# A change to a kernel

A Trainium2 kernel in raw Bass for eight cores. Each change is traced through the code before it is run; then its result is given, and at the end why.

## The inputs

From the reference program:

~~~python
D_MODEL = 2048
BATCH = 1
SEQ = 512
DEPTH = 1
N_MEM = 256
HEAD_DIM = 128
GDN_HEADS = 8
SB_HEADS = 4
MEM_HEADS = 4
GDN_WIDTH = GDN_HEADS * HEAD_DIM
SB_WIDTH = SB_HEADS * HEAD_DIM
MEM_WIDTH = MEM_HEADS * HEAD_DIM
MIX_WIDTH = GDN_WIDTH + SB_WIDTH + MEM_WIDTH
IN_COLS = 4 * GDN_WIDTH + 2 * GDN_HEADS + 3 * SB_WIDTH + MEM_WIDTH
CONV_WIDTH = 4
GDN_CHUNK = 64
SB_BLOCK = 128
PEER_HEADS = 8
PEER_N_KEYS = 128
PEER_N_EXPERTS = PEER_N_KEYS * PEER_N_KEYS
PEER_TOPK = 16
PEER_D_HALF = 128
PEER_D_QUERY = 2 * PEER_D_HALF
PEER_TOKEN_BLOCK = 128
DEEPNORM_ALPHA = (2 * DEPTH) ** 0.25
DEEPNORM_BETA = (8 * DEPTH) ** -0.25
LN_EPS = 1e-5
RMS_EPS = 1e-6
kernel_name = 'hybrid_gdn_stickbreak_mem_peer_deepnorm'
_drawn_inputs = setup_inputs
def setup_inputs(seed: int = 0) -> dict:
    key = jax.random.key(seed)
    ks = jax.random.split(key, 32)
    f32 = jnp.float32
    L = DEPTH
    def nrm(k, shape, scale):
        return jax.random.normal(k, shape, f32) * scale
    def gain(k, shape):
        return 1.0 + 0.02 * jax.random.normal(k, shape, f32)
    def bias(k, shape):
        return 0.02 * jax.random.normal(k, shape, f32)
    dt = jnp.exp(jax.random.uniform(ks[6], (L, GDN_HEADS), f32, math.log(1e-3), math.log(1e-1)))
    return {
        'x': nrm(ks[0], (BATCH, SEQ, D_MODEL), 1.0),
        'mem': nrm(ks[1], (BATCH, N_MEM, D_MODEL), 1.0),
        'ln_emb_w': gain(ks[2], (D_MODEL,)),
        'ln_emb_b': bias(ks[3], (D_MODEL,)),
        'w_in': nrm(ks[4], (L, D_MODEL, IN_COLS), D_MODEL ** -0.5),
        'conv_w': nrm(ks[5], (L, CONV_WIDTH, 3 * GDN_WIDTH), CONV_WIDTH ** -0.5),
        'a_log': jnp.log(jax.random.uniform(ks[7], (L, GDN_HEADS), f32, 1.0, 16.0)),
        'dt_bias': dt + jnp.log(-jnp.expm1(-dt)),
        'gdn_norm_w': gain(ks[8], (L, HEAD_DIM)),
        'sb_norm_w': gain(ks[9], (L, SB_WIDTH)),
        'mem_norm_w': gain(ks[10], (L, MEM_WIDTH)),
        'ln_mem_w': gain(ks[11], (L, D_MODEL)),
        'ln_mem_b': bias(ks[12], (L, D_MODEL)),
        'w_mem_kv': nrm(ks[13], (L, D_MODEL, 2 * MEM_WIDTH), D_MODEL ** -0.5),
        'w_out': nrm(ks[14], (L, MIX_WIDTH, D_MODEL), MIX_WIDTH ** -0.5 * DEEPNORM_BETA),
        'ln1_w': gain(ks[15], (L, D_MODEL)),
        'ln1_b': bias(ks[16], (L, D_MODEL)),
        'peer_wq': nrm(ks[17], (L, D_MODEL, PEER_HEADS * PEER_D_QUERY), D_MODEL ** -0.5),
        'peer_keys1': nrm(ks[18], (L, PEER_N_KEYS, PEER_D_HALF), PEER_D_HALF ** -0.5),
        'peer_keys2': nrm(ks[19], (L, PEER_N_KEYS, PEER_D_HALF), PEER_D_HALF ** -0.5),
        'peer_u': nrm(ks[20], (L, PEER_N_EXPERTS, D_MODEL), D_MODEL ** -0.5),
        'peer_v': nrm(ks[21], (L, PEER_N_EXPERTS, D_MODEL), DEEPNORM_BETA),
        'ln2_w': gain(ks[22], (L, D_MODEL)),
        'ln2_b': bias(ks[23], (L, D_MODEL)),
    }
def setup_inputs(seed=0):
    import zlib
    import numpy as np
    out = dict(_drawn_inputs(seed))
    spreads = {}
    factors = {'gdn_norm_w': 3.017,
     'sb_norm_w': 3.048,
     'mem_norm_w': 2.969,
     'ln2_w': 2.826,
     'ln2_b': 2.879}
    for name, (base, spread) in spreads.items():
        noise = np.random.default_rng([zlib.crc32(name.encode()), seed]).standard_normal(out[name].shape)
        drawn = base * np.exp(spread * noise) if base else spread * noise
        out[name] = __import__('jax').numpy.asarray(drawn.astype(out[name].dtype))
    for name, factor in factors.items():
        out[name] = (out[name] * factor).astype(out[name].dtype)
    return out
~~~

## The kernel

This version passes the check below. Parts that the changes do not touch are left out, as marked.

~~~python
from contextlib import ExitStack, contextmanager
import numpy as np
import concourse.bass as bass
from concourse import mybir
F32 = mybir.dt.float32
F32R = mybir.dt.float32r
U32 = mybir.dt.uint32
ALU = mybir.AluOpType
ACT = mybir.ActivationFunctionType
AX_X = mybir.AxisListType.X
CORES = 8
P = 128
T = 512
OWN = T // CORES
# ... lines 15 to 17 left out
D = 2048
KD = D // P
M = 256
MB = M // P
GH, SH, MH = 8, 4, 4
HEADS = GH + SH + MH
# ... lines 24 to 26 left out
PH, KEYS, TOPK = 8, 128, 16
EXPERTS = KEYS * KEYS
HALVES = P // OWN
PICKS = TOPK // HALVES
STEPS = PH * PICKS
UNIT = 2048
COLS = 512
DB = D // COLS
KQ = UNIT // COLS
LN_EPS, RMS_EPS = 1e-5, 1e-6
ALPHA = 2.0 ** 0.25
SCALE = float(P) ** -0.5
# ... lines 39 to 45 stand in the diff
U_SQ, U_MQ, U_SK, U_SV = range(4)
U_Q, U_K, U_V, U_Z = range(4)
UNITS_MEM, UNITS_ATT, UNITS_GDN, UNITS_OUT, UNITS_Q = 2 * MH, 4 * SH, 4 * GH, DB * HEADS // KQ, 2 * PH
EARLY_HEADS = [*range(GH, HEADS), *range(GH - 1)]
# ... lines 50 to 56 stand in the diff
Q0 = OUT0 + UNITS_OUT
IS_SPLIT = [True] * UNITS_MEM + [u in (U_SK, U_SV) for _ in range(SH) for u in range(4)]
IS_SPLIT += [u in (U_K, U_V) for _ in range(GH) for u in range(4)]
# ... lines 60 to 72 stand in the diff
AHEAD = 31
FILLS = [[6] + [5] * 16 + [5] * 2 + [4] + [3, 4, 3, 4, 3, 4, 3] + [2, 2]] * (GH - 2)
FILLS += [[6] + [5] * 16 + [5] * 2 + [2] + [1] * 7 + [1, 0], [3] + [2] * 2 + [4, 5] * 7 + [4] * 2 + [4] + [3] * 7 + [0]]
SHARED, SHARE = range(2, UNITS_MEM), 1408
PLAIN_START = 6
def over_blocks(tile):
    return tile.unsqueeze(1).to_broadcast([P, TB, tile.shape[-1]])
def over_columns(col):
    return col.unsqueeze(2).to_broadcast([P, TB, P])
def blocks(tile):
    return tile.rearrange("p (b n) -> p b n", b=TB)
def twice(tile):
    return tile.unsqueeze(1).to_broadcast([P, HALVES, OWN])
class Chain:
    def __init__(self, eng, sem):
        self.eng, self.sem, self.n = eng, sem, 0
    def mark(self, ins):
        self.n += 1
        ins.then_inc(self.sem, 1)
    def wait(self):
        self.eng.wait_ge(self.sem, self.n)
# ... lines 94 to 99 left out
        ctx.semaphores = []
# ... lines 101 to 103 left out
def phase_semaphore(nc, ctx, name):
    ctx.semaphores.append(nc.alloc_semaphore(name))
    return ctx.semaphores[-1]
class Core:
    def __init__(self, nc, ctx, dram):
        self.nc, self.dram = nc, dram
        def sb(name, shape, dt=F32):
# ... lines 111 to 116 stand in the diff
        self.tri_ge = sb("tri_ge", [P, P])
        self.half_neg = sb("half_neg", [P, TB + 1])
# ... lines 119 to 146 stand in the diff
        if c < GDN0:
            return self.dram["w_att"][c - ATT0]
        if c < OUT0:
            return self.dram["w_gdn"][c - GDN0]
# ... lines 151 to 162 stand in the diff
    def wait_loaded(self, eng, c):
# ... lines 164 to 178 stand in the diff
    def split_lo(self, eng, c):
        hi, lo = self.parts(c)
        eng.wait_ge(self.s_hi, ORDER[c] + 1)
        cols = slice(0, SHARE if c in SHARED else UNIT)
        eng.tensor_tensor(lo[:, cols], self.slot(c)[:, cols], hi[:, cols].bitcast(F32), ALU.subtract).then_inc(self.s_lo, PIECES)
    def split_piece(self, eng, c, i):
        hi, lo = self.parts(c)
        cols = slice(i * PIECE, (i + 1) * PIECE)
        if i == 0:
            eng.wait_ge(self.s_hi, ORDER[c] + 1)
        eng.tensor_tensor(lo[:, cols], self.slot(c)[:, cols], hi[:, cols].bitcast(F32), ALU.subtract).then_inc(self.s_lo, 1)
    def split_rest(self, eng, c):
        hi, lo = self.parts(c)
        eng.wait_ge(self.s_hi, ORDER[c] + 1)
        eng.tensor_tensor(lo[:, SHARE:], self.slot(c)[:, SHARE:], hi[:, SHARE:].bitcast(F32), ALU.subtract).then_inc(self.s_rest, 1)
    def wait_split(self, eng, c):
        eng.wait_ge(self.s_lo, PIECES * (ORDER[c] + 1))
        if c in SHARED:
            eng.wait_ge(self.s_rest, SHARED.index(c) + 1)
    def project_split(self, pe, out, c, hi, lo, part=(0, SPLIT_MM)):
        w_hi, w_lo = self.parts(c)
        for m in range(*part):
# ... lines 201 to 206 left out
            if m == SPLIT_MM - 1:
                mm.then_inc(self.s_split_used, 1)
    def project_plain(self, pe, out, c, x, part=(0, PLAIN_MM)):
        for k in range(*part):
# ... lines 211 to 213 left out
            if k == PLAIN_MM - 1:
                mm.then_inc(self.s_plain_used, 1)
def constants(core):
    nc = core.nc
    with phase(nc) as ctx:
# ... lines 219 to 221 left out
        def _(pool):
# ... lines 223 to 239 left out
class LayerNorm:
# ... lines 241 to 243 left out
        self.core, self.slots = core, slots
# ... lines 245 to 254 left out
    def variance(self, dve, chain, n, rows=P):
        m = n % self.slots
        chain.link(dve.bn_aggr(self.mean_var[0:rows, m, :], self.stats[0:rows, m, :, :]))
        dve.tensor_scalar(self.var[0:rows, m, :], self.mean_var[0:rows, m, 1:2], LN_EPS, None, ALU.add).then_inc(self.s_var, 1)
    def power(self, pool, n, rows=P):
        m = n % self.slots
        pool.wait_ge(self.s_var, n + 1)
        pool.tensor_tensor(self.rstd[0:rows, m, :], self.var[0:rows, m, :], self.core.half_neg[0:rows, 0:1], ALU.pow).then_inc(self.s_rstd, 1)
    def shift_of(self, dve, n, rows=P):
        m = n % self.slots
        dve.wait_ge(self.s_rstd, n + 1)
        dve.scalar_tensor_tensor(out=self.shift[0:rows, m, :], in0=self.mean_var[0:rows, m, 0:1], scalar=-1.0,
                                 in1=self.rstd[0:rows, m, :], op0=ALU.mult, op1=ALU.mult).then_inc(self.s_shift, 1)
    def scale(self, act, n, out, x, rows=P):
        m = n % self.slots
        act.wait_ge(self.s_shift, n + 1)
        act.activation(out, x, ACT.Identity, scale=self.rstd[0:rows, m, :], bias=self.shift[0:rows, m, :]).then_inc(self.s_scaled, 1)
    def center(self, dve, out, x, weight, rows=P):
        dve.scalar_tensor_tensor(out=out, in0=x, scalar=self.mean_var[0:rows, 0, 0:1], in1=weight,
                                 op0=ALU.subtract, op1=ALU.mult).then_inc(self.s_scaled, 1)
    def finish(self, dve, n, x, bias, signal, rows=P):
# ... lines 276 to 278 left out
    def weigh(self, eng, n, x, weight):
        eng.wait_ge(self.s_scaled, n + 1)
        eng.tensor_tensor(x, x, weight, ALU.mult).then_inc(self.s_weighed, 1)
    def add_bias(self, eng, n, x, bias, signal):
        eng.wait_ge(self.s_weighed, n + 1)
        eng.tensor_tensor(x, x, bias, ALU.add).then_inc(signal, 1)
def embed(core):
    nc, dram = core.nc, core.dram
    tiles = [("mem", b) for b in range(MB)] + [("x", b) for b in range(TB)]
    OWN_TILE = len(tiles) - 1
    SLOTS, BANKS = 3, 4
    with phase(nc) as ctx:
        def sb(name, shape, dt=F32):
            return ctx.enter_context(nc.sbuf_tensor(name, shape, dt))
        def sem(name):
            return phase_semaphore(nc, ctx, "embed_" + name)
        mem_hi, mem_lo = sb("mem_hi", [P, KD, M], F32R), sb("mem_lo", [P, KD, M], F32R)
        rows = [core.raw[:, EARLY, :], core.raw[:, EARLY + 3, :], core.h1[:, :]]
# ... lines 297 to 303 left out
        s_row, s_kept = [sem(f"rows_loaded{r}") for r in range(SLOTS)], sem("own_rows_kept")
        s_normed, s_turned, s_t_hi, s_t_lo = sem("rows_normed"), sem("rows_turned"), sem("turned_hi"), sem("turned_lo")
# ... lines 306 to 314 left out
        def _(sp):
            def load_rows(n):
                kind, b = tiles[n]
                sp.dma_start(row(n), dram[kind][b * P:(b + 1) * P, :]).then_inc(s_row[n % SLOTS], 16)
            def load_params(tile, name, signal):
                sp.dma_start(tile, dram[name].partition_broadcast(P)).then_inc(signal, 16)
            sp.dma_start(mem_weight_row, dram["ln_mem_w"].unsqueeze(0)).then_inc(s_mem_weight, 16)
# ... lines 322 to 324 left out
            sp.dma_start(real[:, :], dram["real_rows"]).then_inc(s_real, 16)
# ... lines 326 to 330 left out
            sp.wait_ge(s_normed, MB)
            load_params(bias, "ln_emb_b", s_bias)
            for n in range(SLOTS, len(tiles)):
                sp.wait_ge(s_turned, 4 * (n - SLOTS + 1))
# ... lines 335 to 346 left out
        def _(pool):
# ... lines 348 to 361 left out
        def _(pe):
# ... lines 363 to 391 left out
        def slots(n, q):
            kind, b = tiles[n]
            hi, lo = (core.act_hi, core.act_lo) if kind == "x" else (mem_hi, mem_lo)
            return [a[:, 4 * q:4 * q + 4, b * P:(b + 1) * P] for a in (hi, lo)]
        @block.scalar
        def _(act):
# ... lines 398 to 425 left out
        def _(dve):
# ... lines 427 to 433 left out
            def low_parts(n):
                for q in range(4):
                    u = 4 * n + q
                    dve.wait_ge(s_t_hi, u + 1)
                    hi, lo = slots(n, q)
# ... lines 439 to 477 left out
def attention(core):
    nc, dram = core.nc, core.dram
    bank = core.bank
    with phase(nc) as ctx:
        def sb(name, shape, dt=F32):
            return ctx.enter_context(nc.sbuf_tensor(name, shape, dt))
        def sem(name):
            return phase_semaphore(nc, ctx, "attention_" + name)
# ... lines 486 to 493 left out
        before, not_before = sb("before", [P, OWN]), sb("not_before", [P, OWN])
# ... lines 495 to 524 left out
        def _(sp):
# ... lines 526 to 531 left out
        def _(pe):
# ... lines 533 to 617 left out
        def _(act):
            act.preload_act_table_set("natural_log_exp_and_others")
            def copied(c, dst, src, signal, scale=1.0):
                act.wait_ge(core.s_split_used if IS_SPLIT[c] else core.s_plain_used, ORDER[c] + 1)
                act.activation(dst, src, ACT.Copy, scale=scale).then_inc(signal, 1)
            def take_turned(s):
                act.wait_ge(s_svt, s + 1)
                act.activation(svt[:, :, :], blocks(SVT_PS), ACT.Copy).then_inc(s_svt_sb, 1)
                act.wait_ge(s_probt, s + 1)
                act.activation(prob_t[:, :, :], PROBT_PS, ACT.Copy).then_inc(s_probt_sb, 1)
# ... lines 628 to 630 left out
            act.activation(wg_parts[:, :, 0, :], wg[:, :, :], ACT.Copy).then_inc(s_g_split, 1)
            for s in range(SH):
# ... lines 633 to 638 left out
                act.activation(z[:, :, :], Z_PS, ACT.Copy).then_inc(s_z_sb, 1)
# ... lines 640 to 644 left out
                act.activation(mvt[:, :, :], MVT_PS.rearrange("p (b n) -> p b n", b=MB), ACT.Copy).then_inc(s_mvt_sb, 1)
# ... lines 646 to 654 left out
        def _(dve):
            def norm(s):
# ... lines 657 to 667 left out
                dve.tensor_tensor(o[:, :, :], o[:, :, :], rstd[:, :].unsqueeze(2).to_broadcast([OWN, 2, P]), ALU.mult).then_inc(s_on, 1)
            def weigh(s):
                dve.wait_ge(s_turned, s + 1)
                for kind, head in ((MEM, GH + SH + s), (STICK, GH + s)):
                    hi, lo = core.o_parts[:, head, 0, :], core.o_parts[:, head, 1, :]
                    w = norm_w[:, 2 * s + kind:2 * s + kind + 1]
                    dve.tensor_scalar(hi, OT_PS[:, kind, :], w, None, ALU.mult).then_inc(s_ot, 1)
# ... lines 675 to 702 left out
        def _(pool):
# ... lines 704 to 707 left out
            pool.tensor_tensor(before[:, :], core.tri_le[:, P - OWN:P], core.ident[:, P - OWN:P], ALU.subtract).then_inc(s_const, 1)
            pool.wait_ge(s_const, 1)
            pool.tensor_scalar(not_before[:, :], before[:, :], 1e30, -1e30, ALU.mult, ALU.add).then_inc(s_const, 1)
            pool.wait_ge(s_const, 2)
            core.split_lo(pool, unit(0, U_SV))
            for s in range(SH):
# ... lines 714 to 716 left out
                pool.tensor_tensor(soft[:, LAST, :], soft[:, LAST, :], before[:, :], ALU.mult).then_inc(s_masked, 1)
# ... lines 718 to 722 left out
def delta_net(core):
    nc, dram = core.nc, core.dram
    bank = core.bank
    Q, K, V, Z = U_Q, U_K, U_V, U_Z
    with phase(nc) as ctx:
        def sb(name, shape, dt=F32):
            return ctx.enter_context(nc.sbuf_tensor(name, shape, dt))
        def sem(name):
            return phase_semaphore(nc, ctx, "delta_" + name)
# ... lines 732 to 762 left out
        s_conv, s_tanh, s_y = ([sem(f"{n}_{x}") for x in "qkvz"] for n in ("conv", "tanh", "silu"))
# ... lines 764 to 771 left out
        s_v_mm, s_v, s_s_mm, s_s = sem("v_new_mm"), sem("v_new_ready"), sem("state_mm"), sem("state_ready")
        s_o_mm, s_o, s_o_sq, s_ms, s_rstd, s_on, s_o_turned, s_ot = (
            sem("o_" + n) for n in ("mm", "scaled", "square_sums", "mean_squares", "rstd", "normed", "turned", "gated"))
        s_rows, s_mixed, s_partial = sem("own_rows_loaded"), sem("columns_mixed"), sem("partial_added")
        block = ctx.enter_context(nc.Block())
        def unit(h, u):
# ... lines 778 to 784 stand in the diff
        def kind(k):
            return gate_cols[:, :, k, :].rearrange("p h b -> p b h")
        def per_head(row):
            return row.unsqueeze(1).to_broadcast([P, TB, GH])
        def quarter(tile, n, half):
            return tile[0:P // 2, n * P + half * (P // 2):n * P + (half + 1) * (P // 2)]
        def quarters(tile, half):
            return tile[0:P // 2, :].rearrange("p (b a n) -> p b a n", b=TB, a=2)[:, :, half, :]
        y_k, y_v = y_kv[:, 0, :], y_kv[:, 1, :]
        in_own = slice(FIRST_OWN, T)
        PRE = {Q: pre_q[:, :], K: pre_kv[:, 0, :], V: pre_kv[:, 1, :], Z: pre_z[:, :]}
        Y = {Q: y_q[:, :], K: y_k, V: y_v, Z: y_z[:, :]}
# ... lines 797 to 800 left out
        def load_runs(eng, h):
            rows = dram["run_rows"].rearrange("(b h) p -> h b p", h=GH)[h]
            eng.dma_start(log_run[:, :].rearrange("p (b n) -> p b n", b=TB), rows.partition_broadcast(P)).then_inc(s_log_run, 16)
        @block.sync
        def _(sp):
            sp.dma_start(dt_bias[:, :], dram["dt_bias"].partition_broadcast(P)).then_inc(s_g_in, 16)
            sp.dma_start(a_log[:, :], dram["a_log"].partition_broadcast(P)).then_inc(s_g_in, 16)
            sp.dma_start(conv_w[:, :, :, :].rearrange("p h c k -> p (h c k)"), dram["conv_w"]).then_inc(s_params, 16)
            sp.dma_start(norm_w[:, :], dram["gdn_norm_w"]).then_inc(s_params, 16)
            sp.dma_start(core.h1[0:OWN, :], dram["h_kept"]).then_inc(s_rows, 16)
            sp.wait_ge(s_run_rows, 1)
# ... lines 812 to 823 stand in the diff
            def broadcast_betas(h):
                pe.wait_ge(s_beta_row, h + 1)
                pe.matmul(bank[:, 3, :], core.ones[:, :], beta_row[:, :, :], start=True, stop=True).then_inc(s_beta_b, 1)
            def turn_keys(h):
# ... lines 828 to 830 left out
                for n in range(TB):
                    mm = pe.transpose(chunk(bank[:, 6, :], n), chunk(y_k, n), core.ident[:, :])
# ... lines 833 to 836 left out
            def project(h, u, part=None):
                if part is None or part[0] == 0:
                    before = {Q: (V, h), K: (Z, h), V: (Q, h + 1), Z: (K, h + 1)}[u]
                    if before[1]:
                        pe.wait_ge(s_copied[before[0]], before[1])
# ... lines 842 to 854 left out
            def mix(n):
                b, term = MIX[n]
                d, i = divmod(b, len(EARLY_HEADS))
                c, place = OUT0 + b // KQ, b % KQ
# ... lines 859 to 873 left out
                if place == KQ - 1 and term != 0:
                    mm.then_inc(core.s_plain_used if term is None else core.s_split_used, 1)
# ... lines 876 to 890 left out
            def turn_outputs(h):
                pe.wait_ge(s_on, h + 1)
                pe.transpose(OT_PS, o[:, :], core.ident[0:OWN, 0:OWN]).then_inc(s_o_turned, 1)
            def turn(h):
                more = h + 1 < GH
                places = iter(FILLS[h])
# ... lines 897 to 943 left out
                for n in range(TB):
# ... lines 945 to 956 left out
                    pe.wait_ge(s_v, TB * h + n + 1)
# ... lines 958 to 979 left out
            flat = glog[:, :, :].rearrange("p b h -> p (b h)")
            pe.matmul(bank[0:TB * GH, 2, 0:P], flat, core.tri_le[:, :], start=True, stop=True).then_inc(s_g_sums, 1)
# ... lines 982 to 997 left out
        def _(act):
# ... lines 999 to 1085 left out
        def _(dve):
            chain = Chain(dve, s_chain)
            def conv(h, x, some):
                if some[0] == 0:
                    dve.wait_ge(s_copied[x], h + 1)
                for tap in some:
                    src, w = PRE[x][:, tap:tap + WIDE[x]], conv_w[:, h, x, tap:tap + 1]
                    if tap == 0:
                        ins = dve.tensor_scalar(Y[x], src, w, None, ALU.mult)
                    else:
                        ins = dve.scalar_tensor_tensor(out=Y[x], in0=src, scalar=w, in1=Y[x], op0=ALU.mult, op1=ALU.add)
# ... lines 1097 to 1137 left out
            def apply_gate(h):
# ... lines 1139 to 1142 left out
                else:
                    hi, lo = core.o_parts[:, h, 0, :], core.o_parts[:, h, 1, :]
# ... lines 1145 to 1154 left out
            def turn(h):
# ... lines 1156 to 1231 left out
                for n in range(TB):
                    dve.wait_ge(s_v_mm, TB * h + n + 1)
                    dve.tensor_copy(chunk(v_new, n), chunk(bank[:, 7, :], n)).then_inc(s_v, 1)
# ... lines 1235 to 1257 left out
            def add_partial(d):
# ... lines 1259 to 1262 left out
                else:
                    dve.wait_ge(core.s_split_used, ORDER[OUT0 + EARLY_BLOCKS // KQ - 1] + 1)
# ... lines 1265 to 1267 left out
            def link(ins):
                g_links[0] += 1
                ins.then_inc(s_g_dve, 1)
# ... lines 1271 to 1321 left out
        def _(pool):
# ... lines 1323 to 1362 left out
            power(GH - 1)
def project_queries(core, pe, h1_t, h, some):
    for k in some:
        i, j = divmod(k, KD // 2)
# ... lines 1367 to 1374 stand in the diff
    nc, dram, h1 = core.nc, core.dram, core.h1
    bank = core.bank
    with phase(nc) as ctx:
        def sb(name, shape, dt=F32):
            return ctx.enter_context(nc.sbuf_tensor(name, shape, dt))
        def sem(name):
            return phase_semaphore(nc, ctx, "mix_out_" + name)
        ln_w, ln_b = core.ln1_params()
        ln = LayerNorm(core, ctx, "ln1", 1)
        s_chain, s_mixed, s_normed = (sem(n) for n in ("dve_chain", "columns_mixed", "h1_normed"))
        s_turned, s_kept = sem("h1_turned"), sem("h1_t_copied")
        block = ctx.enter_context(nc.Block())
        QUARTER_KD = KD // DB
        last_unit = Q0 - 1
        def cols(tile, d):
            return tile[:, d * COLS:(d + 1) * COLS]
# ... lines 1391 to 1402 stand in the diff
            for d in range(DB):
                mm = pe.matmul(bank[:, OUT_BANK[d], :], core.o_last[:, :, :].rearrange("p a n -> p (a n)"),
                               cols(core.slot(last_unit), d), start=False, stop=True)
                mm.then_inc(s_mixed if d < DB - 1 else core.s_plain_used, 1)
            for d in range(DB):
                pe.wait_ge(s_normed, d + 1)
                for j in range(QUARTER_KD):
                    k = QUARTER_KD * d + j
                    mm = pe.transpose(bank[:, 4 + d, j * P:(j + 1) * P], h1[:, k * P:(k + 1) * P], core.ident[:, :])
# ... lines 1412 to 1415 left out
            pe.wait_ge(s_kept, DB)
            project_queries(core, pe, h1_t, 0, range(KD - QUARTER_KD, KD))
        @block.scalar
        def _(act):
            for d in range(DB):
                act.wait_ge(s_turned, d + 1)
                act.activation(h1_t[:, QUARTER_KD * d:QUARTER_KD * (d + 1), :],
                               bank[:, 4 + d, :].rearrange("p (k n) -> p k n", k=QUARTER_KD), ACT.Copy).then_inc(s_kept, 1)
        @block.vector
        def _(dve):
            chain = Chain(dve, s_chain)
            for d in range(DB):
                if d < DB - 1:
                    dve.wait_ge(s_mixed, d + 1)
                else:
                    dve.wait_ge(core.s_plain_used, ORDER[last_unit] + 1)
# ... lines 1432 to 1435 left out
            for some in (range(DB // 2), range(DB // 2, DB)):
                for d in some:
                    ln.center(dve, cols(h1, d), bank[:, OUT_BANK[d], :], cols(ln_w, d))
                dve.wait_ge(ln.s_rstd, 1)
                for d in some:
                    ln.finish(dve, d, cols(h1, d), cols(ln_b, d), s_normed)
        @block.gpsimd
        def _(pool):
            ln.power(pool, 0)
# ... lines 1445 to 1459 stand in the diff
        rank_i, rank = sb("rank_i", [P, 2, TOPK], U32), sb("rank", [P, 2, TOPK])
        hit, chosen = sb("hit", [P, 2, C]), sb("chosen", [P, 2, TOPK])
# ... lines 1462 to 1473 stand in the diff
        s_folded, s_normed, s_iota = sem("halves_folded"), sem("out_normed"), sem("iota_made")
# ... lines 1475 to 1486 stand in the diff
                sp.wait_ge(s_normed, d + 1)
                sp.dma_start(dram["out"][:, d * COLS:(d + 1) * COLS], cols(out_rows, d)).then_inc(core.s_out, 16)
            sp.wait_ge(core.s_out, 16 * DB)
        @block.tensor
# ... lines 1491 to 1547 stand in the diff
            def top16(x, spare, val, idx, n):
                for b in range(n):
                    chain.mark(dve.max(val[:, b, 0:8], x[:, b, :]))
                chain.wait()
                for b in range(n):
                    chain.mark(dve.max_index(idx[:, b, 0:8], val[:, b, 0:8], x[:, b, :]))
                    chain.mark(dve.match_replace(spare[:, b, :], val[:, b, 0:8], x[:, b, :], NEG))
                chain.wait()
                for b in range(n):
                    chain.mark(dve.max(val[:, b, 8:16], spare[:, b, :]))
                chain.wait()
                for b in range(n):
                    chain.mark(dve.max_index(idx[:, b, 8:16], val[:, b, 8:16], spare[:, b, :]))
                chain.wait()
# ... lines 1562 to 1569 stand in the diff
                dve.wait_ge(s_read, h + 1)
                top16(cand, cand_left, top, pos, 1)
                chain.mark(dve.tensor_scalar(rank_i[:, 0, :], pos[:, 0, :], 4, None, ALU.logical_shift_right))
                chain.mark(dve.tensor_scalar(rank_i[:, 1, :], pos[:, 0, :], TOPK - 1, None, ALU.bitwise_and))
                dve.tensor_tensor(gate[:, :], top[:, 0, :], top[:, 0, 0:1].to_broadcast([P, TOPK]), ALU.subtract).then_inc(s_shifted, 1)
                chain.wait()
                chain.link(dve.tensor_copy(rank[:, :, :], rank_i[:, :, :]))
                chain.link(dve.tensor_tensor(hits, rank[:, :, :].unsqueeze(3).to_broadcast(pair),
                                             iota[:, :].unsqueeze(1).unsqueeze(1).to_broadcast(pair), ALU.is_equal))
                chain.link(dve.tensor_tensor(hits, hits, best_f[:, :, :].unsqueeze(2).to_broadcast(pair), ALU.mult))
                chain.link(dve.tensor_reduce(chosen[:, :, :], hits, AX_X, ALU.add))
                here = slice(PICKS * h, PICKS * (h + 1))
                for half in range(HALVES):
                    rows, mine = slice(half * OWN, (half + 1) * OWN), slice(half * PICKS, (half + 1) * PICKS)
                    dve.scalar_tensor_tensor(out=expert[rows, here], in0=chosen[rows, 0, mine], scalar=float(KEYS), in1=chosen[rows, 1, mine],
                                             op0=ALU.mult, op1=ALU.add).then_inc(s_expert, 1)
                dve.wait_ge(s_exp, h + 1)
                chain.link(dve.reciprocal(inv[:, :], total[:, :]))
                for half in range(HALVES):
                    rows, mine = slice(half * OWN, (half + 1) * OWN), slice(half * PICKS, (half + 1) * PICKS)
# ... lines 1590 to 1596 stand in the diff
                here = slice(GROUP * g, GROUP * (g + 1))
                dve.wait_ge(s_gelu, g + 1)
                dve.wait_ge(s_gates, HALVES * (GROUP * g // PICKS + 1))
                dve.tensor_tensor(weights[:, here], dots[:, here], gates[:, here], ALU.mult).then_inc(s_weights, 1)
            def accumulate(e):
                dve.wait_ge(s_v[e % V_SLOTS], 16 * (e // V_SLOTS + 1))
# ... lines 1603 to 1609 stand in the diff
                    dot(i)
                if i >= LAG:
                    if (i - LAG) % GROUP == 0:
                        weigh((i - LAG) // GROUP)
                    accumulate(i - LAG)
# ... lines 1615 to 1619 left out
            dve.tensor_scalar(acc[:, :], h1[:, :], first_half[:, :], None, ALU.mult).then_inc(s_acc, 1)
            for h in range(PH):
# ... lines 1622 to 1625 left out
            for i in range(STEPS, STEPS + LAG):
                step(i)
            for d in range(DB):
# ... lines 1629 to 1633 left out
            for d in range(DB):
                ln.center(dve, cols(out_rows, d), bank[0:OWN, 4 + d, :], cols(ln_w, d), OWN)
            dve.wait_ge(ln.s_rstd, 1)
            for d in range(DB):
# ... lines 1638 to 1646 stand in the diff
                if i < STEPS:
                    if i % PICKS == 0:
# ... lines 1649 to 1660 stand in the diff
        core = Core(nc, ctx, dram)
        constants(core)
        with ExitStack() as act_ctx:
            core.open_activations(act_ctx)
            with ExitStack() as mem_ctx:
                core.open_memory(mem_ctx)
                embed(core)
# ... lines 1668 to 1674 stand in the diff
def kernel(**inputs):
    import concourse.bacc as bacc
    from concourse.bass_utils import run_bass_kernel_spmd
    a = {k: np.asarray(v) for k, v in inputs.items()}
    def by_column_block(w):
        n = w.shape[1] // P
        return w.reshape(KD, P, n, P).transpose(2, 1, 0, 3).reshape(n, P, UNIT)
    def by_head_block(w):
        w = w.reshape(HEADS, P, DB, COLS)
        early = w[EARLY_HEADS].transpose(2, 0, 1, 3).reshape(EARLY_BLOCKS // KQ, KQ, P, COLS)
        return np.concatenate([early.transpose(0, 2, 1, 3).reshape(-1, P, UNIT), w[GH - 1].reshape(1, P, UNIT)])
# ... lines 1686 to 1692 left out
    shared = {
# ... lines 1694 to 1701 left out
        "att_norm_w": np.stack([a["mem_norm_w"][0].reshape(MH, P), a["sb_norm_w"][0].reshape(SH, P)],
                               axis=1).reshape(MH + SH, P).T,
# ... lines 1704 to 1713 left out
    for core in range(CORES):
# ... lines 1715 to 1721 left out
    dram = {name[3:]: nc.dram_tensor(name, v.shape, F32, kind="ExternalInput").ap() for name, v in maps[0].items()}
    dram["h_kept"] = nc.dram_tensor("h_kept", (OWN, D), F32).ap()
    dram["run_rows"] = nc.dram_tensor("run_rows", (TB * GH, P), F32).ap()
    dram["out"] = nc.dram_tensor("out", (OWN, D), F32, kind="ExternalOutput").ap()
# ... lines 1726 to 1728 left out
~~~

## The check

Each version is built for the chip and then run in the instruction-level simulator with its race detector on. The run must end, and the outputs must be finite and agree with the reference within bounds. A version can fail by a data race, a semaphore race, a deadlock, NaN or inf, wrong values, a read of memory that it has not written, or a refusal by the build. The simulator fills memory that was never written with NaN and refuses most reads of bytes that still belong to an earlier tile. The race detector takes semaphore waits and drains, with what follows from them, as order. Queue order serves between TensorE's matmuls and transposes, except in the row-tile case below; on another engine it does not order a compute instruction's write after an earlier compute instruction's read, whatever the distance. It also counts as data races, when nothing orders them, two engines on one PSUM bank and 32-partition quadrant, reads included; two matmuls from different row tiles of one tiling mode into one bank and quadrant; and two Pool instructions in which different Q7 cores both read or both write the same 16 partitions, the cores being counted from each operand's start partition. A wait on an engine's compute instruction covers its earlier compute instructions. Most reads of SBUF or PSUM bytes last written under another tensor's name are refused, padding included.

## Change 1, to the kernel above

~~~diff
--- before.py
+++ after.py
@@ -39,7 +39,8 @@
 NEG = -3.0e38
 RAW = 6
 EARLY = RAW - 4
-LATE_RAW = 5
+HI_SLOT, LO_SLOT, PART_SLOT = RAW, RAW + 4, RAW + 8
+SLOTS = RAW + 12
 G_RUN, G_BETA_HALF, G_NEG_BETA, G_BETA_EXP, G_TO_END, G_TOTAL = range(6)
 G_KINDS = 6
 U_MK, U_MV = range(2)
@@ -50,7 +51,8 @@
 EARLY_BLOCKS = DB * len(EARLY_HEADS)
 GATES_BANK = 6
 OUT_BANK = (2, 3, 0, 1)
-QUERY_BANK, SCORE_BANK = OUT_BANK[0], (0, 3)
+QUERY_BANK = OUT_BANK[:2]
+SCORES = [(4, 0, 1), (5, 0, 2), (1, 0, 3), (6, 0, 5), (6, 1, 5), (7, 0, 7), (7, 1, 7), (0, 0, 8)]
 ATT0 = UNITS_MEM
 GDN0 = ATT0 + UNITS_ATT
 OUT0 = GDN0 + UNITS_GDN
@@ -60,13 +62,19 @@
 PLAIN_MIX = (1, 2)
 IS_SPLIT += [i not in PLAIN_MIX for i in range(UNITS_OUT - 1)] + [False] * (1 + UNITS_Q)
 UNITS = len(IS_SPLIT)
+MIX_SPLIT = [c for c in range(OUT0, Q0 - 1) if IS_SPLIT[c]]
 ORDER = [sum(x == IS_SPLIT[c] for x in IS_SPLIT[:c]) for c in range(UNITS)]
-SLOT = [c % (EARLY if c < UNITS_MEM else RAW) for c in range(Q0 + RAW)]
-SLOT += [RAW + n for n in range(LATE_RAW)]
-SLOT += [SLOT[c - RAW - LATE_RAW] for c in range(len(SLOT), UNITS)]
+SLOT = [c % (EARLY if c < UNITS_MEM else RAW) for c in range(OUT0 + RAW)]
+SLOT += [LO_SLOT + i for i in range(4)]
+SLOT += [SLOT[OUT0 + i] for i in range(UNITS_OUT - RAW - 4)]
+LATER = [SLOT[OUT0 + i] for i in range(RAW + 4, UNITS_OUT)]
+SLOT += [PART_SLOT + 2, PART_SLOT + 3] + [LO_SLOT + i for i in range(4)]
+SLOT += [LATER[0], LATER[1], HI_SLOT, LATER[2], HI_SLOT + 1, LATER[3], HI_SLOT + 2, LATER[4], HI_SLOT + 3, LATER[5]]
+LN1_SLOT = PART_SLOT
+assert len(SLOT) == UNITS
 EARLIER = [[b for b in range(c) if SLOT[b] == SLOT[c]] for c in range(UNITS)]
 SPLIT_MM, PLAIN_MM = 3 * KD, KD
-MIX_SLOTS = KD * T // UNIT
+HI_RING = 4
 MIX = [(b, term) for b in range(EARLY_BLOCKS) for term in (range(2) if IS_SPLIT[OUT0 + b // KQ] else (None,))]
 PIECES = 4
 PIECE = UNIT // PIECES
@@ -111,6 +119,9 @@
             return ctx.enter_context(nc.sbuf_tensor(name, shape, dt))
         def sem(name):
             return ctx.enter_context(nc.semaphore(name))
+        def over(name, other, shape, dt=F32, other_shape=None, other_dt=F32R):
+            place = -(-nc.sbuf_base // 32) * 32
+            return sb(name, shape, dt), nc.alloc_sbuf_tensor_at(other, other_shape or shape, other_dt, offset=place)
         self.ident = sb("ident", [P, P])
         self.ones = sb("ones", [P, P])
         self.tri_le = sb("tri_le", [P, P])
@@ -119,28 +130,29 @@
         self.both = sb("both", [P, P])
         self.o_last = sb("o_last", [P, HALVES, OWN])
         self.h1 = sb("h1", [P, D])
-        self.raw = sb("w_raw", [P, RAW, UNIT])
+        self.raw, self.mix_lo = over("w_raw", "w_lo_in_place", [P, RAW, UNIT])
         self.bank = ctx.enter_context(nc.psum_tensor("bank", [P, 8, 512], F32))
-        self.s_loaded = [sem(f"w_loaded{r}") for r in range(RAW + LATE_RAW)]
+        self.act_hi, self.act_hi_raw = over("act_hi", "act_hi_raw", [P, KD, T], F32R, [P, 4, UNIT], F32)
+        self.act_lo, self.act_lo_raw = over("act_lo", "act_lo_raw", [P, KD, T], F32R, [P, 4, UNIT], F32)
+        self.w_hi, self.w_hi_raw = over("w_hi", "w_hi_raw", [P, 2, UNIT], F32R, [P, 2, UNIT], F32)
+        self.w_lo, self.w_lo_raw = over("w_lo", "w_lo_raw", [P, 2, UNIT], F32R, [P, 2, UNIT], F32)
+        self.slots = [a[:, j, :] for a, n in ((self.raw, RAW), (self.act_hi_raw, 4), (self.act_lo_raw, 4), (self.w_hi_raw, 2), (self.w_lo_raw, 2))
+                      for j in range(n)]
+        self.s_loaded = [sem(f"w_loaded{r}") for r in range(SLOTS)]
         self.s_hi, self.s_lo, self.s_rest = sem("w_hi_done"), sem("w_lo_done"), sem("w_lo_rest_done")
         self.s_split_used, self.s_plain_used = sem("w_split_used"), sem("w_plain_used")
         self.s_ln1, self.s_out = sem("ln1_params_loaded"), sem("out_written")
     def open_activations(self, ctx):
         def sb(name, shape, dt=F32):
             return ctx.enter_context(self.nc.sbuf_tensor(name, shape, dt))
-        self.act_hi, self.act_lo = sb("act_hi", [P, KD, T], F32R), sb("act_lo", [P, KD, T], F32R)
         self.act_own = sb("act_own", [P, KD, PAD + OWN])
         self.o_parts = sb("o_parts", [P, HEADS, 2, OWN], F32R)
-        self.w_hi, self.w_lo = (sb(n, [P, 2, UNIT], F32R) for n in ("w_hi", "w_lo"))
     def open_memory(self, ctx):
         self.mk, self.mv = (ctx.enter_context(self.nc.sbuf_tensor(n, [P, MH, M], F32)) for n in ("mk", "mv"))
-    def open_late_slots(self, ctx):
-        self.late_raw = ctx.enter_context(self.nc.sbuf_tensor("late_raw", [P, LATE_RAW, UNIT], F32))
     def slot(self, c):
-        n = SLOT[c]
-        return self.raw[:, n, :] if n < RAW else self.late_raw[:, n - RAW, :]
+        return self.slots[SLOT[c]]
     def ln1_params(self):
-        return [self.slot(Q0 + 2 + i) for i in range(2)]
+        return [self.slots[LN1_SLOT + i] for i in range(2)]
     def source(self, c):
         if c < ATT0:
             return self.dram["w_mem_kv"][c]
@@ -151,12 +163,20 @@
         if c < Q0:
             return self.dram["w_out"][c - OUT0]
         return self.dram["peer_wq"][c - Q0]
+    def wait_used(self, eng, c):
+        eng.wait_ge(self.s_split_used if IS_SPLIT[c] else self.s_plain_used, ORDER[c] + 1)
     def wait_slot(self, sp, c):
-        before = EARLIER[c][-1:]
-        if before and IS_SPLIT[before[0]]:
+        before, n = EARLIER[c][-1:], SLOT[c]
+        if before and IS_SPLIT[before[0]] and before[0] <= OUT0:
             self.wait_split(sp, before[0])
         elif before:
-            sp.wait_ge(self.s_plain_used, ORDER[before[0]] + 1)
+            self.wait_used(sp, before[0])
+        elif n >= PART_SLOT:
+            self.wait_used(sp, OUT0)
+        elif n >= LO_SLOT:
+            sp.wait_ge(self.s_split_used, ORDER[OUT0])
+        elif n >= HI_SLOT:
+            self.wait_used(sp, MIX_SPLIT[len(MIX_SPLIT) - HI_RING + n - HI_SLOT])
     def load_unit(self, sp, c):
         self.wait_slot(sp, c)
         sp.dma_start(self.slot(c), self.source(c)).then_inc(self.s_loaded[SLOT[c]], 16)
@@ -164,15 +184,16 @@
         eng.wait_ge(self.s_loaded[SLOT[c]], 16 * (len(EARLIER[c]) + 1))
     def parts(self, c):
         if OUT0 < c < Q0:
-            j = (ORDER[c] - ORDER[OUT0] - 1) % MIX_SLOTS
-            flat = (a[:, :, :].rearrange("p k t -> p (k t)") for a in (self.act_hi, self.act_lo))
-            return [a[:, j * UNIT:(j + 1) * UNIT] for a in flat]
+            j, n = (ORDER[c] - ORDER[OUT0] - 1) % HI_RING, SLOT[c]
+            hi, lo = (a[:, :, :].rearrange("p k t -> p (k t)") for a in (self.act_hi, self.act_lo))
+            lo = self.mix_lo[:, n, :] if n < RAW else lo[:, (n - LO_SLOT) * UNIT:(n - LO_SLOT + 1) * UNIT]
+            return hi[:, j * UNIT:(j + 1) * UNIT], lo
         return self.w_hi[:, ORDER[c] % 2, :], self.w_lo[:, ORDER[c] % 2, :]
     def split_hi(self, act, c):
         n = ORDER[c]
         self.wait_loaded(act, c)
         if OUT0 < c < Q0:
-            act.wait_ge(self.s_split_used, max(ORDER[OUT0], n + 1 - MIX_SLOTS))
+            act.wait_ge(self.s_split_used, max(ORDER[OUT0], n + 1 - HI_RING))
         elif n >= 2:
             act.wait_ge(self.s_split_used, n - 1)
         act.activation(self.parts(c)[0], self.slot(c), ACT.Copy).then_inc(self.s_hi, 1)
@@ -778,7 +799,6 @@
             return GDN0 + 4 * h + u
         def later(h, u):
             return unit(h + 2, u) if h + 2 < GH else MIX_SPLIT[(K, V).index(u)]
-        MIX_SPLIT = [c for c in range(OUT0, Q0 - 1) if IS_SPLIT[c]]
         EARLY_HI = 4
         def chunk(tile, n):
             return tile[:, n * P:(n + 1) * P]
@@ -812,12 +832,12 @@
             sp.dma_start(dram["run_rows"], run_rows).then_inc(s_run_kept, 16)
             sp.wait_ge(s_run_kept, 16)
             load_runs(sp, 0)
-            for c in range(GDN0 + RAW, Q0 + 2):
+            for c in range(GDN0 + RAW, OUT0 + RAW + 7):
                 core.load_unit(sp, c)
-            for i, (tile, name) in enumerate(zip(core.ln1_params(), ("ln1_w", "ln1_b"))):
-                core.wait_slot(sp, Q0 + 2 + i)
+            core.wait_used(sp, OUT0)
+            for tile, name in zip(core.ln1_params(), ("ln1_w", "ln1_b")):
                 sp.dma_start(tile, dram[name].partition_broadcast(P)).then_inc(core.s_ln1, 16)
-            for c in range(Q0 + 4, Q0 + RAW - 1):
+            for c in [Q0, Q0 + 1, *range(OUT0 + RAW + 7, Q0), *range(Q0 + 2, UNITS - 1)]:
                 core.load_unit(sp, c)
         @block.tensor
         def _(pe):
@@ -1367,8 +1387,9 @@
         c = Q0 + 2 * h + i
         if j == 0:
             core.wait_loaded(pe, c)
-        mm = pe.matmul(core.bank[:, QUERY_BANK, 0:2 * P], h1_t[:, k, :], core.slot(c)[:, j * 2 * P:(j + 1) * 2 * P],
-                       start=(k == 0), stop=(k == KD - 1))
+        for u in range(2):
+            mm = pe.matmul(core.bank[:, QUERY_BANK[u], 0:OWN], core.slot(c)[:, (2 * j + u) * P:(2 * j + u + 1) * P], h1_t[:, k, 0:OWN],
+                           start=(k == 0), stop=(k == KD - 1))
         if j == KD // 2 - 1:
             mm.then_inc(core.s_plain_used, 1)
 def mix_out(core, h1_t, keys, s_keys):
@@ -1391,12 +1412,7 @@
         @block.sync
         def _(sp):
             sp.dma_start(keys[:, :, :], dram["peer_keys"].rearrange("p (s k) -> p s k", s=2)).then_inc(s_keys, 16)
-            for c in range(Q0 + RAW, Q0 + RAW + LATE_RAW):
-                core.load_unit(sp, c)
-            core.load_unit(sp, Q0 + RAW - 1)
-            sp.wait_ge(s_normed, DB)
-            for c in range(Q0 + 2, Q0 + 4):
-                core.load_unit(sp, c)
+            core.load_unit(sp, UNITS - 1)
         @block.tensor
         def _(pe):
             core.wait_loaded(pe, last_unit)
@@ -1445,15 +1461,15 @@
 def experts(core, h1_t, keys, s_keys):
     nc, dram, h1 = core.nc, core.dram, core.h1
     bank = core.bank
-    U_SLOTS, V_SLOTS, V_LATE, LAG, GROUP = 5, 5, 4, 5, 4
+    U_SLOTS, V_SLOTS, V_LATE, LAG, GROUP = 9, 9, 4, 5, 4
     C = TOPK * TOPK
     with phase(nc) as ctx:
         def sb(name, shape, dt=F32):
             return ctx.enter_context(nc.sbuf_tensor(name, shape, dt))
         def sem(name):
             return phase_semaphore(nc, ctx, "experts_" + name)
-        q, q_t = sb("q", [P, 2, P]), sb("q_t", [P, 2, P])
-        score, left = sb("score", [P, 2, KEYS]), sb("left", [P, 2, KEYS])
+        q_t = sb("q_t", [P, 2, HALVES, OWN])
+        left = sb("left", [P, 2, KEYS])
         best, best_i, best_f = sb("best", [P, 2, TOPK]), sb("best_i", [P, 2, TOPK], U32), sb("best_f", [P, 2, TOPK])
         cand, cand_left = sb("cand", [P, 1, C]), sb("cand_left", [P, 1, C])
         top, pos = sb("top", [P, 1, TOPK]), sb("pos", [P, 1, TOPK], U32)
@@ -1462,12 +1478,15 @@
         gate, total, inv = sb("gate", [P, TOPK]), sb("gate_total", [P, 1]), sb("gate_inv", [P, 1])
         expert, gates = sb("expert", [P, STEPS], U32), sb("gates", [P, STEPS])
         dots, weights = sb("dots", [P, STEPS]), sb("weights", [P, STEPS])
-        u_rows, v_rows, acc = sb("u_rows", [P, U_SLOTS, D]), sb("v_rows", [P, V_SLOTS, D]), sb("acc", [P, D])
+        rows, acc = sb("rows", [P, 2, D]), sb("acc", [P, D])
         first_half, iota = sb("first_half", [P, 1]), sb("iota", [P, TOPK])
-        ln_w, ln_b = core.raw[0:OWN, 0, :], core.raw[0:OWN, 1, :]
+        U_PLACES = [(core.slots[LN1_SLOT + i], Q0) for i in range(2)] + [(core.slot(Q0 + i), Q0 + i) for i in range(2)]
+        U_PLACES += [(rows[:, i, :], None) for i in range(2)] + [(core.slot(Q0 + i), Q0 + i) for i in range(2, 5)]
+        V_PLACES = [(core.slot(Q0 + i), Q0 + i) for i in range(5, 14)]
+        ln_w, ln_b = (core.slot(Q0 + i)[0:OWN, :] for i in (14, 15))
         ln = LayerNorm(core, ctx, "ln2", 1)
         s_params, s_chain, s_const = sem("ln2_params_loaded"), sem("dve_chain"), sem("constants")
-        s_q, s_q_turned, s_q_t, s_score_mm, s_score, s_read = sem("q_copied"), sem("q_turned"), sem("q_t_copied"), sem("score_mm"), sem("score_copied"), sem("score_read")
+        s_q_t, s_score_mm, s_read = sem("q_t_copied"), sem("score_mm"), sem("score_read")
         s_shifted, s_exp, s_expert, s_gates = sem("top_shifted"), sem("top_exp"), sem("experts_chosen"), sem("gates_ready")
         s_u, s_v = [sem(f"u_rows{r}") for r in range(U_SLOTS)], [sem(f"v_rows{r}") for r in range(V_SLOTS)]
         s_dot, s_gelu, s_weights, s_acc = sem("dots"), sem("gelu"), sem("weights"), sem("accumulated")
@@ -1475,12 +1494,13 @@
         block = ctx.enter_context(nc.Block())
         def cols(tile, d):
             return tile[:, d * COLS:(d + 1) * COLS]
-        out_rows = v_rows[0:OWN, 0, :]
+        def scores(h):
+            place, half, _ = SCORES[h]
+            return bank[:, place, half * 2 * KEYS:(half + 1) * 2 * KEYS].rearrange("p (u k) -> p u k", u=2)
+        out_rows = V_PLACES[0][0][0:OWN, :]
         @block.sync
         def _(sp):
-            for c in range(Q0 + RAW + LATE_RAW, UNITS):
-                core.load_unit(sp, c)
-            sp.wait_ge(core.s_plain_used, ORDER[UNITS - 1] + 1)
+            core.wait_used(sp, UNITS - 1)
             for tile, name in ((ln_w, "ln2_w"), (ln_b, "ln2_b")):
                 sp.dma_start(tile, dram[name].partition_broadcast(OWN)).then_inc(s_params, 16)
             for d in range(DB):
@@ -1491,57 +1511,56 @@
         def _(pe):
             for h in range(PH):
                 if h:
-                    pe.wait_ge(s_q, h)
+                    pe.wait_ge(s_q_t, h)
                     project_queries(core, pe, h1_t, h, range(KD))
-                pe.wait_ge(s_q, h + 1)
-                for u in range(2):
-                    mm = pe.transpose(bank[:, 1, u * P:(u + 1) * P], q[:, u, :], core.ident[:, :])
-                mm.then_inc(s_q_turned, 1)
-                if h >= 2:
-                    pe.wait_ge(s_score, h - 1)
                 pe.wait_ge(s_q_t, h + 1)
                 if h == 0:
                     pe.wait_ge(s_keys, 16)
                 for u in range(2):
-                    mm = pe.matmul(bank[:, SCORE_BANK[h % 2], u * KEYS:(u + 1) * KEYS], q_t[:, u, :], keys[:, u, :], start=True, stop=True)
+                    mm = pe.matmul(scores(h)[:, u, :], q_t[:, u, :, :].rearrange("p a n -> p (a n)"), keys[:, u, :], start=True, stop=True)
                 mm.then_inc(s_score_mm, 1)
+            pe.wait_ge(s_read, PH)
             for d in range(DB):
                 pe.wait_ge(s_acc, STEPS + 1 + d)
                 pe.matmul(bank[0:OWN, 4 + d, :], core.both[:, 0:OWN], cols(acc, d), start=True, stop=True).then_inc(s_folded, 1)
         @block.scalar
         def _(act):
             def queries(h):
-                act.wait_ge(core.s_plain_used, ORDER[Q0 + 2 * h + 1] + 1)
-                act.activation(q[:, :, :].rearrange("p s n -> p (s n)"), bank[:, QUERY_BANK, 0:2 * P], ACT.Copy).then_inc(s_q, 1)
-                act.wait_ge(s_q_turned, h + 1)
-                act.activation(q_t[:, :, :].rearrange("p s n -> p (s n)"), bank[:, 1, 0:2 * P], ACT.Copy).then_inc(s_q_t, 1)
-            def scores(h):
-                act.wait_ge(s_score_mm, h + 1)
-                if h:
-                    act.wait_ge(s_read, h)
-                act.activation(score[:, :, :].rearrange("p s k -> p (s k)"), bank[:, SCORE_BANK[h % 2], 0:2 * KEYS], ACT.Copy).then_inc(s_score, 1)
+                core.wait_used(act, Q0 + 2 * h + 1)
+                for u in range(2):
+                    q = bank[:, QUERY_BANK[u], 0:OWN].unsqueeze(1).to_broadcast([P, HALVES, OWN])
+                    ins = act.activation(q_t[:, u, :, :], q, ACT.Copy)
+                ins.then_inc(s_q_t, 1)
             def exps(h):
                 act.wait_ge(s_shifted, h + 1)
                 act.activation(gate[:, :], gate[:, :], ACT.Exp, accum_out=total[:, :]).then_inc(s_exp, 1)
-            def gelus(h):
-                for g in range(PICKS // GROUP * h, PICKS // GROUP * (h + 1)):
-                    act.wait_ge(s_dot, GROUP * (g + 1))
-                    here = slice(GROUP * g, GROUP * (g + 1))
-                    act.activation(dots[:, here], dots[:, here], ACT.Gelu).then_inc(s_gelu, 1)
+            def gelu(g):
+                act.wait_ge(s_dot, GROUP * (g + 1))
+                here = slice(GROUP * g, GROUP * (g + 1))
+                act.activation(dots[:, here], dots[:, here], ACT.Gelu).then_inc(s_gelu, 1)
+            GROUPS = PICKS // GROUP
             queries(0)
-            scores(0)
             act.preload_act_table_set("exp_and_others")
-            for h in range(PH):
-                if h + 1 < PH:
-                    queries(h + 1)
-                    scores(h + 1)
+            queries(1)
+            exps(0)
+            queries(2)
+            exps(1)
+            act.preload_act_table_set("gelu_and_others")
+            queries(3)
+            gelu(0)
+            queries(4)
+            queries(5)
+            gelu(1)
+            queries(6)
+            queries(7)
+            for h in range(2, PH):
+                act.preload_act_table_set("exp_and_others")
                 exps(h)
-                if h:
-                    act.preload_act_table_set("gelu_and_others")
-                    gelus(h - 1)
-                    if h + 1 < PH:
-                        act.preload_act_table_set("exp_and_others")
-            gelus(PH - 1)
+                act.preload_act_table_set("gelu_and_others")
+                for g in range(GROUPS * (h - 1), GROUPS * h):
+                    gelu(g)
+            for g in range(GROUPS * (PH - 1), GROUPS * PH):
+                gelu(g)
         @block.vector
         def _(dve):
             chain = Chain(dve, s_chain)
@@ -1562,8 +1581,8 @@
             pair = [P, 2, TOPK, TOPK]
             hits = hit[:, :, :].rearrange("p s (k a) -> p s k a", a=TOPK)
             def route(h):
-                dve.wait_ge(s_score, h + 1)
-                top16(score, left, best, best_i, 2)
+                dve.wait_ge(s_score_mm, SCORES[h][2])
+                top16(scores(h), left, best, best_i, 2)
                 chain.mark(dve.tensor_copy(best_f[:, :, :], best_i[:, :, :]))
                 dve.tensor_tensor(cand[:, 0, :].rearrange("p (k a) -> p k a", a=TOPK), best[:, 0, :].unsqueeze(2).to_broadcast([P, TOPK, TOPK]),
                                   best[:, 1, :].unsqueeze(1).to_broadcast([P, TOPK, TOPK]), ALU.add).then_inc(s_read, 1)
@@ -1590,7 +1609,7 @@
                     dve.tensor_scalar(gates[rows, here], gate[rows, mine], inv[rows, :], None, ALU.mult).then_inc(s_gates, 1)
             def dot(e):
                 dve.wait_ge(s_u[e % U_SLOTS], 16 * (e // U_SLOTS + 1))
-                x = u_rows[:, e % U_SLOTS, :]
+                x = U_PLACES[e % U_SLOTS][0]
                 dve.scalar_tensor_tensor(out=x, in0=x, scalar=1.0, in1=h1[:, :], op0=ALU.mult, op1=ALU.mult,
                                          accum_out=dots[:, e:e + 1]).then_inc(s_dot, 1)
             def weigh(g):
@@ -1603,7 +1622,7 @@
                 dve.wait_ge(s_weights, e // GROUP + 1)
                 dve.wait_ge(s_acc, e + 1)
                 for some in [slice(0, D)] if e < STEPS - 1 else [slice(d * COLS, (d + 1) * COLS) for d in range(DB)]:
-                    dve.scalar_tensor_tensor(out=acc[:, some], in0=v_rows[:, e % V_SLOTS, some], scalar=weights[:, e:e + 1], in1=acc[:, some],
+                    dve.scalar_tensor_tensor(out=acc[:, some], in0=V_PLACES[e % V_SLOTS][0][:, some], scalar=weights[:, e:e + 1], in1=acc[:, some],
                                              op0=ALU.mult, op1=ALU.add).then_inc(s_acc, 1)
             def step(i):
                 if i < STEPS:
@@ -1638,9 +1657,12 @@
                 ln.finish(dve, d, cols(out_rows, d), cols(ln_b, d), s_normed, OWN)
         @block.gpsimd
         def _(pool):
-            def gather(table, e, rows, slots, landed):
-                pool.indirect_dma_start(rows[:, e % slots, :], None, dram[table],
-                                        bass.IndirectOffsetOnAxis(ap=expert[:, e:e + 1], axis=0)).then_inc(landed[e % slots], 16)
+            def gather(table, e, places, landed):
+                tile, c = places[e % len(places)]
+                if e < len(places) and c is not None:
+                    core.wait_used(pool, c)
+                pool.indirect_dma_start(tile, None, dram[table],
+                                        bass.IndirectOffsetOnAxis(ap=expert[:, e:e + 1], axis=0)).then_inc(landed[e % len(places)], 16)
             pool.iota(iota[:, :], pattern=[[1, TOPK]], base=0, channel_multiplier=0,
                       allow_small_or_imprecise_dtypes=True).then_inc(s_iota, 1)
             for i in range(STEPS + V_LATE):
@@ -1649,12 +1671,12 @@
                         pool.wait_ge(s_expert, HALVES * (i // PICKS + 1))
                     if i >= U_SLOTS:
                         pool.wait_ge(s_dot, i - U_SLOTS + 1)
-                    gather("peer_u", i, u_rows, U_SLOTS, s_u)
+                    gather("peer_u", i, U_PLACES, s_u)
                 if i >= V_LATE:
                     e = i - V_LATE
                     if e >= V_SLOTS:
                         pool.wait_ge(s_acc, e - V_SLOTS + 2)
-                    gather("peer_v", e, v_rows, V_SLOTS, s_v)
+                    gather("peer_v", e, V_PLACES, s_v)
             ln.power(pool, 0, OWN)
 def build(nc, dram, stop=99):
     with ExitStack() as ctx:
@@ -1668,7 +1690,6 @@
                 attention(core)
             delta_net(core)
         h1_t = ctx.enter_context(nc.sbuf_tensor("h1_t", [P, KD, P], F32))
-        core.open_late_slots(ctx)
         keys, s_keys = ctx.enter_context(nc.sbuf_tensor("keys", [P, 2, KEYS], F32)), ctx.enter_context(nc.semaphore("keys_loaded"))
         mix_out(core, h1_t, keys, s_keys)
         experts(core, h1_t, keys, s_keys)
~~~

### Trace

**Step 1. Hunks in order.**
1. `HI_SLOT, LO_SLOT, PART_SLOT` = 6, 10, 14; `SLOTS` = 18. `LATE_RAW` goes.
2. `QUERY_BANK` = (2, 3); `SCORES` gives bank, half and wait count per head.
3. `SLOT` is rebuilt, `HI_RING` = 4 replaces `MIX_SLOTS`, and `MIX_SPLIT` becomes global.
4. `over` places second names on `raw`, `act_hi`, `act_lo`, `w_hi`, `w_lo`; these become permanent.
5. `wait_used`, `wait_slot`, `parts` and `split_hi` change; mix lows go in place.
6. The `delta_net` SP load order changes.
7. `project_queries` gives the transposed query directly, in two banks.
8. `mix_out` SP loads only `UNITS - 1`.
9. `experts`: `q`, `score`, `u_rows`, `v_rows` go; nine U and nine V places; the PE, ACT and Pool streams change; DVE reads scores in PSUM.
10. `late_raw` goes.

**Step 2. The slot table.** `OWN` = 64, `HALVES` = 2, `UNITS_OUT` = 16, `PICKS` = 8, `STEPS` = 64. Mix units 0..5 keep c % 6; 6..9 take slots 10..13; 10..15 reuse the slots of 0..5. Queries: Q0, Q0+1 take 16, 17; Q0+2..5 take 10..13; Q0+6..15 take L0, L1, 6, L2, 7, L3, 8, L4, 9, L5. That is 2+4+10 = 16, so the `assert` holds.

**Step 3. Can a load overwrite a live part?** `MIX_SPLIT` is mix units 0, 3, 4, ..., 14, thirteen entries. `j` is 0 for unit 3, 1 for 4, 3 for 6, 0 for 7, then 0, 1, 2, 3 for 11..14. Slot 6 waits for `MIX_SPLIT[9]`, unit 11, j = 0; slot 9 for unit 14, j = 3. These match the last readers. Slots 14..17 wait for OUT0 used; only units up to OUT0 use `w_hi` and `w_lo`, as `parts` shows. Slots 10..13 first load at `s_split_used >= ORDER[OUT0]`, the same count under which `split_hi` may overwrite `act_hi`.

**Step 4. In-place lows.** Unit 3 sits in raw, its high in `act_hi`. `split_piece` waits `s_hi`, so ACT has finished reading the raw slot; each DVE piece reads its own columns of `w_raw` and writes the same columns of `w_lo_in_place`. Pieces are disjoint, so none reads bytes already renamed. The next load, unit 13, has `before` = unit 3, which exceeds OUT0, so SP takes `wait_used`, not `wait_split`. OUT0 itself uses `w_lo`, so `before[0] <= OUT0` is the right edge. The mix lines themselves are left out.

**Step 5. Hi ring reuse.** Index n replaces n-4, and the wait is n+1-4 = n-3 uses, which includes n-4. This equals the old count, since `MIX_SLOTS` was 16·512/2048 = 4.

**Step 6. Does SP in `delta_net` lock?** It loads through OUT0+12, then waits OUT0 used, loads ln1, Q0, Q0+1, then OUT0+13..15 and Q0+2..14. OUT0+6 waits for the GDN split projections, whose units precede it on SP. OUT0+10 waits for the split of OUT0, OUT0+11 for unit 1 used, OUT0+12 for unit 2; units 0..5 are already queued. OUT0+13 needs unit 3 used. The query waits go 10, 11, 11, 12, 12, 13, 13, 14, 14, all mixed early (60 blocks = 15 units). Only `UNITS - 1` needs Q0-1, and it is in `mix_out`. No cycle appears.

**Step 7. Query arithmetic.** Stationary is `slot[:, (2j+u)·128 : +128]`, moving `h1_t[:, k, 0:64]`; the result is [128 query columns, 64 tokens], already transposed. The two row halves are copies (`o_last` holds the 64 tokens per half), so the broadcast over `HALVES` rebuilds 128 columns. `start` at k = 0 is in separate banks, so neither clears the other. The unit's increment is on u = 1 at the last j.

**Step 8. Bank 3 in `mix_out`.** Does head 0 write it while DVE still reads output block 1? `center` for d = 0 and d = 1 both precede the `finish` that makes `s_normed` 1, and PE waits `s_normed` before any projection. The remaining DVE reads are banks 0 and 1. The projection's intermediate lines are left out, but they stand inside the loop after that wait.

**Step 9. Score banks.** Heads 0, 1, 2 take 4, 5, 1; heads 3, 4 share 6; 5, 6 share 7; head 7 takes 0. Queries hold 2, 3. Route 3 waits for 5 score sets, so PE has finished both halves of bank 6; route 5 waits for 7, same for bank 7. Final folds write 4..7 after `pe.wait_ge(s_read, PH)`. `match_replace` and `max_index` each have one PSUM input, which the Trainium skill's PSUM page allows; their output is SBUF.

**Step 10. `q_t` reuse.** `queries(h)` waits for the last projection of head h, issued after the scores of h-1; matmuls complete in program order. PE waits `s_q_t` ≥ h before rewriting banks 2, 3; the second ACT copy's increment covers the first.

**Step 11. ACT against DVE and Pool.** ACT: q0 q1 e0 q2 e1 q3 g0 q4 q5 g1 q6 q7 e2 g2 g3 e3 and so on. The order of e and g is the old one; only queries move. PE queries need no DVE. q4 sits behind g0, needing dots 0..3 from U0..3. U places 0..8 wait at most for Q0+4 (head 2). V0 waits Q0+5, V3 Q0+8 (head 4, after q3), V4 Q0+9. Pool reaches U8, needing route 1, which e1 frees. V5 waits Q0+10, head 5, after q4; V7 head 6, after q5, before g1. g1 needs dot 7; U7 comes before V3 on Pool. U9 needs `s_dot` 1, V9 `s_acc` 2. Last trip: U63 needs 55 dots, V63 `s_acc` 56. The DVE loop lines are left out, but the unchanged e/g order suits it.

**Step 12. Places and output.** The U and V slots are {14,15,16,17,rows,10,11,12} with two rows, and {13, L0, L1, 6, L2, 7, L3, 8, L4}: disjoint, and ln2 takes 9 and L5 after `UNITS - 1` is used. `V_PLACES[0]` now serves e = 63 (63 % 9 = 0), and `out_rows` lies on it. Is that read ended first? The fold waits `s_acc` 65..68, the final pieces; the centers come after the folds, so yes by semaphore. All reads use the name last written by the DMA.

**Step 13. Space.** `late_raw` (40 KiB) and 80 KiB of rows go, 16 KiB of `rows` and the retained tensors of 96 KiB come; the experts phase holds roughly 200 KiB at most, while `embed`, `attention` and `delta_net` keep their total.

**Step 14. Weighing.** No fault is found. The riskiest access is the in-place low over the raw slot, closed by `eng.wait_ge(self.s_hi, ORDER[c] + 1)` and `self.wait_used(sp, before[0])`. The remaining doubt is hidden mix lines and the placement of aliases. The forecast is a pass.

Verdict before the run: it passes the check (chance of passing: 79 in 100).

### Result

The version passed the check. It also gave the right result on a Trainium2 chip.

## Why change 1 passed

A near version failed with a data race:

~~~text
PsumBankConflict: PSUM bank conflict (core 0): PE WRITE(bank) and the earlier DVE READ(bank) both use PSUM bank 4, partitions 0-31, and nothing orders them: the earlier instruction is DVE instruction #850 and engine PE is only synchronized with DVE instructions through #844.
Prior Instruction I-6998 : DVE MatchReplace out=[dt.float32@left_set+128:[[256, 128], [1, 128]]] in=[dt.float32@best_set+16:[[32, 128], [1, 8]], dt.float32@bank_set+2176:[[4096, 128], [1, 128]]] imm_value=-3e+38  update:S[experts_dve_chain]++1
[cut]
~~~

From that version to this one:

~~~diff
--- before.py
+++ after.py
@@ -52,5 +52,6 @@
 GATES_BANK = 6
 OUT_BANK = (2, 3, 0, 1)
-QUERY_BANK, SCORE_BANK = ((2, 3), (0, 1)), 4
+QUERY_BANK = OUT_BANK[:2]
+SCORES = [(4, 0, 1), (5, 0, 2), (1, 0, 3), (6, 0, 5), (6, 1, 5), (7, 0, 7), (7, 1, 7), (0, 0, 8)]
 ATT0 = UNITS_MEM
 GDN0 = ATT0 + UNITS_ATT
@@ -1388,5 +1389,5 @@
             core.wait_loaded(pe, c)
         for u in range(2):
-            mm = pe.matmul(core.bank[:, QUERY_BANK[h % 2][u], 0:OWN], core.slot(c)[:, (2 * j + u) * P:(2 * j + u + 1) * P], h1_t[:, k, 0:OWN],
+            mm = pe.matmul(core.bank[:, QUERY_BANK[u], 0:OWN], core.slot(c)[:, (2 * j + u) * P:(2 * j + u + 1) * P], h1_t[:, k, 0:OWN],
                            start=(k == 0), stop=(k == KD - 1))
         if j == KD // 2 - 1:
@@ -1495,6 +1496,6 @@
             return tile[:, d * COLS:(d + 1) * COLS]
         def scores(h):
-            here = slice(h % 2 * 2 * KEYS, (h % 2 + 1) * 2 * KEYS)
-            return bank[:, SCORE_BANK + h // 2, here].rearrange("p (u k) -> p u k", u=2)
+            place, half, _ = SCORES[h]
+            return bank[:, place, half * 2 * KEYS:(half + 1) * 2 * KEYS].rearrange("p (u k) -> p u k", u=2)
         out_rows = V_PLACES[0][0][0:OWN, :]
         @block.sync
@@ -1510,7 +1511,6 @@
         def _(pe):
             for h in range(PH):
-                if h >= 2:
-                    pe.wait_ge(s_q_t, h - 1)
                 if h:
+                    pe.wait_ge(s_q_t, h)
                     project_queries(core, pe, h1_t, h, range(KD))
                 pe.wait_ge(s_q_t, h + 1)
@@ -1529,5 +1529,5 @@
                 core.wait_used(act, Q0 + 2 * h + 1)
                 for u in range(2):
-                    q = bank[:, QUERY_BANK[h % 2][u], 0:OWN].unsqueeze(1).to_broadcast([P, HALVES, OWN])
+                    q = bank[:, QUERY_BANK[u], 0:OWN].unsqueeze(1).to_broadcast([P, HALVES, OWN])
                     ins = act.activation(q_t[:, u, :, :], q, ACT.Copy)
                 ins.then_inc(s_q_t, 1)
@@ -1582,5 +1582,5 @@
             hits = hit[:, :, :].rearrange("p s (k a) -> p s k a", a=TOPK)
             def route(h):
-                dve.wait_ge(s_score_mm, h + 1)
+                dve.wait_ge(s_score_mm, SCORES[h][2])
                 top16(scores(h), left, best, best_i, 2)
                 chain.mark(dve.tensor_copy(best_f[:, :, :], best_i[:, :, :]))
~~~

The easiest break is DVE reading scores straight from PSUM while PE writes another head's scores. The rule comes from the skill's PSUM page and the message: two engines on one bank and 32-partition quadrant collide, disjoint columns included.

The near version put heads 2n and 2n+1 into the two halves of bank 4 + n, and its route waited only for `s_score_mm` ≥ h + 1. Head 0's read could therefore meet head 1's matmul in bank 4. The message fits. The MatchReplace reads `bank_set+2176` = 4·512 + 128, which is bank 4, second 128 columns of half 0, so it belongs to head 0's `top16`. The message as shown does not name the PE write, but only head 1's score matmul fits: the one other PE write into bank 4 after this read is the fold, which waits for `s_read` and `s_acc`.

In this version `SCORES` gives heads 0, 1, 2 and 7 banks 4, 5, 1 and 0 alone. Banks 0 and 1 are free because `QUERY_BANK = OUT_BANK[:2]` keeps queries in 2 and 3. Heads 3 and 4 share bank 6 and 5 and 6 share bank 7, but `dve.wait_ge(s_score_mm, SCORES[h][2])` waits for 5 or 7 score sets, so PE has finished both halves before DVE reads. `pe.wait_ge(s_read, PH)` then guards the folds into 4 to 7. On the chip the near version was not run.

The trace in hindsight. Step 9 decided it: it paired each shared bank with its wait, 5 for bank 6 and 7 for bank 7, and closed the folds with `s_read`. Step 11 has one false clause, "needing route 1, which e1 frees": U8 waits for `s_expert` ≥ 4, and route 1 adds the last two of these counts before its own `dve.wait_ge(s_exp, h + 1)`, so for this wait, of the exps, only e0 is needed, through route 0. The verdict does not depend on it. Step 6's list of query waits is incomplete: it covers Q0+6..14 only, while Q0 and Q0+1 wait for OUT0 used and Q0+2..5 for mix units 6..9 used, which come earlier still, so no cycle follows. Steps 4, 8 and 11 rested partly on left-out lines, and step 13 was an estimate. The result settles the doubts about the hidden mix lines and the aliases for the runs made, in the simulator and on the chip.

To carry over. When a copy out of PSUM is dropped and an engine reads the matmul result in place, check for each bank whether a later matmul into its other columns can run during the read. Then, for example, give that result its own bank, wait for the last writer of the bank, or make the later matmul wait for the read, as `pe.wait_ge(s_read, PH)` does for the folds.
